# A change to a kernel

A Trainium2 kernel in Tile. Each change is traced through the code before it is run; then its result is given, and at the end why.

## The inputs

From the reference program:

~~~python
D_MODEL = 1024
BATCH = 1
SEQ = 512
DEPTH = 2
GRID_W = 64
CTX_LEN = 256
MIX_W = D_MODEL
FN_W = MIX_W // 4
FN_GROUPS = 4
FN_GD = FN_W // FN_GROUPS
NA_HD = 64
NA_W = 3 * MIX_W // 8
NA_HEADS = NA_W // NA_HD
NA_KH = 8
NA_KW = 16
GLA_HEADS = 4
GLA_V_W = MIX_W - FN_W - NA_W
GLA_DV = GLA_V_W // GLA_HEADS
GLA_QK_W = GLA_V_W // 2
GLA_DK = GLA_QK_W // GLA_HEADS
GLA_RANK = 16
GLA_GATE_NORM = 16.0
GLA_CHUNK = 64
ROPE_BASE = 10000.0
D_FF = ((8 * D_MODEL // 3 + 255) // 256) * 256
N_IN = FN_W + 3 * NA_W + 2 * GLA_QK_W + 2 * GLA_V_W + 2 * GLA_RANK
EPS = 1e-6
kernel_name = "hybrid_fnet_natten_gla_prefix_block"
F32 = jnp.float32
_drawn_inputs = setup_inputs
def setup_inputs(seed: int = 0) -> dict:
    key = jax.random.key(seed)
    ks = jax.random.split(key, 20)
    nrm = lambda k, shape, s: jax.random.normal(k, shape, F32) * s
    return {
        "x": nrm(ks[0], (BATCH, SEQ, D_MODEL), 1.0),
        "c": nrm(ks[1], (BATCH, D_MODEL), 1.0),
        "ctx": nrm(ks[2], (BATCH, CTX_LEN, D_MODEL), 1.0),
        "c_ctx": nrm(ks[3], (D_MODEL,), 1.0),
        "ada_w": nrm(ks[4], (DEPTH, D_MODEL, 6 * D_MODEL), 0.5 * D_MODEL ** -0.5),
        "ada_b": nrm(ks[5], (DEPTH, 6 * D_MODEL), 0.01),
        "norm_mix": 1.0 + nrm(ks[6], (DEPTH, D_MODEL), 0.02),
        "norm_ffn": 1.0 + nrm(ks[7], (DEPTH, D_MODEL), 0.02),
        "w_in": nrm(ks[8], (DEPTH, D_MODEL, N_IN), D_MODEL ** -0.5),
        "fnet_w": nrm(ks[9], (DEPTH, FN_W, FN_W), FN_W ** -0.5),
        "na_q_norm": 1.0 + nrm(ks[10], (DEPTH, NA_HD), 0.02),
        "na_k_norm": 1.0 + nrm(ks[11], (DEPTH, NA_HD), 0.02),
        "na_rpb": nrm(ks[12], (DEPTH, NA_HEADS, 2 * NA_KH - 1, 2 * NA_KW - 1), 0.1),
        "gla_alpha_w": nrm(ks[13], (DEPTH, 2, GLA_RANK, GLA_QK_W), GLA_RANK ** -0.5),
        "gla_alpha_b": nrm(ks[14], (DEPTH, 2, GLA_QK_W), 0.1),
        "gla_o_norm": 1.0 + nrm(ks[15], (DEPTH, GLA_DV), 0.02),
        "w_out": nrm(ks[16], (DEPTH, MIX_W, D_MODEL), MIX_W ** -0.5),
        "ffn_w1": nrm(ks[17], (DEPTH, D_MODEL, D_FF), D_MODEL ** -0.5),
        "ffn_w3": nrm(ks[18], (DEPTH, D_MODEL, D_FF), D_MODEL ** -0.5),
        "ffn_w2": nrm(ks[19], (DEPTH, D_FF, D_MODEL), D_FF ** -0.5),
    }
def setup_inputs(seed=0):
    import zlib
    import numpy as np
    out = dict(_drawn_inputs(seed))
    spreads = {}
    factors = {'ada_b': 3.68,
     'norm_mix': 7.434,
     'norm_ffn': 6.552,
     'na_q_norm': 8.0,
     'na_k_norm': 8.0,
     'na_rpb': 8.0,
     'gla_alpha_b': 7.155,
     'gla_o_norm': 8.0}
    for name, (base, spread) in spreads.items():
        noise = np.random.default_rng([zlib.crc32(name.encode()), seed]).standard_normal(out[name].shape)
        drawn = base * np.exp(spread * noise) if base else spread * noise
        out[name] = __import__('jax').numpy.asarray(drawn.astype(out[name].dtype))
    for name, factor in factors.items():
        out[name] = (out[name] * factor).astype(out[name].dtype)
    return out
~~~

## The kernel

This version passes the check below. Parts that the changes do not touch are left out, as marked.

~~~python
from contextlib import ExitStack
import numpy as np
import concourse.bacc as bacc
import concourse.bass as bass
import concourse.tile as tile
from concourse import mybir
from concourse.bass_utils import run_bass_kernel_spmd
F32 = mybir.dt.float32
F32R = mybir.dt.float32r
U32 = mybir.dt.uint32
AF = mybir.ActivationFunctionType
ALU = mybir.AluOpType
AX = mybir.AxisListType.X
PSUM = bass.MemoryType.PSUM
DM = 1024
KD = 8
TL, TC = 512, 256
DEPTH = 2
NFF = 22
EPS = 1e-6
NEG = -1e30
PACE = (((1,),(0,),(1,),(1,),(1,),(1,)),((0,),(1,),(1,),(0,)))
FF_PARTS = ((0, 8), (8, 15), (15, 22))
def _consts():
# ... lines 25 to 51 left out
    def dft(L):
        i = np.arange(L)
        th = 2 * np.pi * ((i[:, None] * i[None, :]) % L) / L
        return np.stack([np.cos(th), np.sin(th)]) / np.sqrt(L)
    c["dftc"] = dft(TC).reshape(2, 2, 128, TC).transpose(0, 2, 1, 3).astype(f)
    m = dft(TL)
    one = np.zeros((TL, 1))
# ... lines 59 to 78 left out
def _layout(inp):
    a = {k: np.asarray(v) for k, v in inp.items()}
    f = np.float32
    h = dict(_consts())
    kp = lambda w: w.reshape(KD, 128, -1).transpose(1, 0, 2)
    h["xt"] = kp(a["x"][0].T)
    h["cxt"] = kp(a["ctx"][0].T)
    h["cc"] = kp(np.stack([a["c"][0], a["c_ctx"]], 1))
    w = a["ada_w"].reshape(DEPTH, KD, 128, 3, 2048).transpose(0, 3, 1, 2, 4)
# ... lines 88 to 94 left out
    fx, nq, nk, nv, gq, gk, gv, gg, ga = np.split(w, pts[:-1], axis=2)
    tm = lambda z: z.reshape(DEPTH, 4, 2, 128, -1).transpose(0, 1, 3, 2, 4)
    h["wfx"] = tm(fx)
    h["wg0"] = tm(np.concatenate([gq, gk, ga], 2))
# ... lines 99 to 109 left out
    h["ogain"] = np.tile(a["gla_o_norm"], (1, 4)).reshape(DEPTH, 1, 384)
# ... lines 111 to 116 left out
    for i, (p, q) in enumerate(FF_PARTS):
        h[f"w2{i}"] = w[:, :, :, :, p:q]
    return {k: np.ascontiguousarray(v, dtype=f) for k, v in h.items()}
def hybrid_kernel(tc, d, out, dbg=None):
    nc = tc.nc
    ctx = ExitStack()
    V, S, G, T = nc.vector, nc.scalar, nc.gpsimd, nc.tensor
    def pool(stack, name, side=None, bufs=1, space=None):
        kw = {"space": space} if space is not None else {}
        if side:
            kw["side"] = side
        return stack.enter_context(tc.tile_pool(name=name, bufs=bufs, reuse_waits="tile", **kw))
    uid = [0]
    def mk(p, shape, dt=F32, tag=None, bufs=None):
        uid[0] += 1
        kw = {}
        if bufs:
            kw["bufs"] = bufs
        return p.tile(shape, dt, tag=tag or f"u{uid[0]}", name=f"{tag or 'u'}_{uid[0]}", **kw)
    def dump(name, ap):
        if dbg and name in dbg:
            nc.sync.dma_start(out=dbg[name], in_=ap)
    psp = pool(ctx, "psum", space=PSUM)
    PA = lambda: mk(psp, [128, 512], F32, "a", 3)
    PB = lambda: mk(psp, [128, 512], F32, "b", 2)
    PY = lambda: mk(psp, [128, 512], F32, "y", 1)
    PM = lambda: mk(psp, [128, 512], F32, "m", 2)
    turn = [0]
    def dense(kinds):
        turn[0] += 1
        return {"a": PA, "b": PB, "m": PM, "y": PY}[kinds[turn[0] % len(kinds)]]()
    def mm(o, l, r, start, stop):
        T.matmul(o, lhsT=l, rhs=r, start=start, stop=stop, skip_group_check=True)
    def mm3(o, lh, ll, rh, rl, start, stop):
        mm(o, lh, rh, start, False)
        mm(o, ll, rh, False, False)
        mm(o, lh, rl, False, stop)
    def tt(e, o, a, b, op):
        e.tensor_tensor(out=o, in0=a, in1=b, op=op)
    def stt(o, a, s, b, op0, op1):
        V.scalar_tensor_tensor(out=o, in0=a, scalar=s, in1=b, op0=op0, op1=op1)
    def act(o, i, f=AF.Identity, **kw):
        S.activation(out=o, in_=i, func=f, **kw)
    def split(src, h, l):
        act(h, src, AF.Copy)
        tt(V, l, src, h.bitcast(F32), ALU.subtract)
    cp = pool(ctx, "const", "left")
    def const(name, shape, dt=F32):
        t = mk(cp, shape, dt)
        nc.sync.dma_start(out=t, in_=d[name])
        return t
# ... lines 168 to 171 left out
    def open_x(name, ctx_too=True):
        st_ = ExitStack()
        xp = pool(st_, f"x{name}", "left")
        return st_, [mk(xp, [128, TL]) for _ in range(KD)], [mk(xp, [128, TC]) for _ in range(KD * ctx_too)]
    def load_x(xs, src):
        for k in range(KD):
            nc.sync.dma_start(out=xs[k], in_=src[:, k])
    xst, xl, xc = open_x("in")
    load_x(xl, d["xt"])
    c32 = mk(cp, [128, KD, 32])
    G.memset(c32, 0.0)
# ... lines 183 to 185 left out
    cu = mk(cp, [128, KD, 2])
    stt(cu, cth, 1.0, cin, ALU.add, ALU.mult)
    V.tensor_scalar(out=c32[:, :, 0:2], in0=cu, scalar1=0.5, scalar2=None, op0=ALU.mult)
    ident = const("ident", [128, 128])
    clock = [0]
    due = {}
    def later(lag, fn):
        due.setdefault(clock[0] + lag, []).append(fn)
    def tick():
        clock[0] += 1
        for fn in due.pop(clock[0], []):
            fn()
    def flush():
        while due:
            tick()
    modT = [mk(cp, [128, 2, 48]) for _ in range(DEPTH)]
    smod = [mk(cp, [128, 2, 2, KD]) for _ in range(DEPTH)]
    def ada_steps(l, qs, rawp, bufs, PS):
        chunks = [(q, k) for q in qs for k in range(KD)]
        def load(q, k):
            w = mk(rawp, [128, 4, 512], F32, "adaw", bufs)
            nc.sync.dma_start(out=w, in_=d["adaw"][3 * l + q - 1, k])
            return w
        nxt = load(*chunks[0])
        for n, (q, k) in enumerate(chunks):
            yield
# ... lines 212 to 214 left out
            for j in range(4):
                mm(ps[32 * j:32 * j + 32, :], c32[:, k, :], w[:, j, :], k == 0, k == KD - 1)
            if n + 1 < len(chunks):
                nxt = load(*chunks[n + 1])
            if k == KD - 1:
                ada_finish(l, q, ps, rawp, PS)
    def ada_finish(l, q, ps, rawp, PS):
        sb = mk(rawp, [128, 512], F32, "adas", 1)
        act(sb, ps, AF.Copy)
        tp = PS()
        for i in range(4):
            T.transpose(tp[:, 128 * i:128 * i + 128], sb[:, 128 * i:128 * i + 128], ident)
        v = tp.rearrange("p (i j s) -> p s i j", i=4, j=4)
        for s in range(2):
            tt(V, modT[l][:, s, 16 * q:16 * q + 16].rearrange("p (j i) -> p i j", i=4), v[:, s],
               adab[l][:, 16 * q:16 * q + 16].rearrange("p (j i) -> p i j", i=4), ALU.add)
            if q == 0:
                stt(smod[l][:, s, 0], modT[l][:, s, 8:16], 1.0, nmix[l], ALU.add, ALU.mult)
            if q == 2:
                stt(smod[l][:, s, 1], modT[l][:, s, 32:40], 1.0, nffn[l], ALU.add, ALU.mult)
    adab, nmix, nffn = [[mk(cp, [128, n]) for _ in range(DEPTH)] for n in (48, KD, KD)]
    def load_ada_consts(l):
        for lst, nm in ((adab, "adab"), (nmix, "nmix"), (nffn, "nffn")):
            nc.sync.dma_start(out=lst[l], in_=d[nm][l])
    drp = pool(ctx, "scratch", space=bass.MemoryType.DRAM)
    def ada_first(n, rawp, bufs):
        w = mk(rawp, [128, KD, 2, 128], F32, "adaw", bufs)
        nc.sync.dma_start(out=w, in_=d["ada0"][n])
        def products():
            ps = PA()
            for k in range(KD):
                for a in range(2):
                    g = 64 * a + 32 * (k % 2)
                    mm(ps[g:g + 32, 0:128], c32[:, k, :], w[:, k, a], k < 2, k >= KD - 2)
            sb = mk(rawp, [128, 128], F32, "adas", 2)
            act(sb, ps[:, 0:128], AF.Copy)
            return sb
        def finish(sb):
            tp = PA()
            T.transpose(tp[:, 0:128], sb, ident)
            v = tp[:, 0:128].rearrange("p (a r s) -> p s a r", a=2, r=2)
            red = mk(rawp, [128, 2, 2], F32, "adar", 2)
            V.tensor_reduce(out=red, in_=v[:, 0:2], op=ALU.add, axis=AX)
            tt(V, modT[0][:, :, n:16:8], red, adab[0][:, None, n:16:8].to_broadcast([128, 2, 2]), ALU.add)
            stt(smod[0][:, :, 0, n:n + 1], modT[0][:, :, 8 + n:9 + n], 1.0,
                nmix[0][:, None, n:n + 1].to_broadcast([128, 2, 1]), ALU.add, ALU.mult)
        return products, finish
    def norm_square(acc, xs, k, n, tp):
        if k == 0:
            act(acc, xs[0], AF.Square)
            return
        sq = mk(tp, [128, TL], F32, "nsq", 2)[:, :n]
        act(sq, xs[k], AF.Square)
        tt(G if n == TC else V, acc, acc, sq, ALU.add)
    def norm_acc(xs, n, tp):
        acc = mk(tp, [128, TL], F32, "nacc", 2)[:, :n]
        for k in range(KD):
            norm_square(acc, xs, k, n, tp)
        return acc, n
    def norm_stats(parts, tp):
        return norm_spread(norm_sums(parts, tp), tp)
    def norm_sums(parts, tp):
        acc, n = parts
        nt = n // 128
        sp = PA()
        for t in range(nt):
            mm(sp[:, t:t + 1], acc[:, 128 * t:128 * t + 128], ones[:, 0:1], t == 0, True)
        ms = mk(tp, [128, 4], F32, "nms", 2)
        V.tensor_scalar(out=ms[:, :nt], in0=sp[:, :nt], scalar1=1.0 / DM, scalar2=EPS, op0=ALU.mult, op1=ALU.add)
        rs = mk(tp, [128, 4], F32, "nrs", 2)
        tt(G, rs[:, :nt], ms[:, :nt], mhalf[:, :nt], ALU.pow)
        return rs, n
    def norm_spread(sums, tp):
        rs, n = sums
        rb = PA()
        for t in range(n // 128):
            dg = mk(tp, [128, 128], F32, "ndg", 4)
            V.tensor_scalar(out=dg, in0=ident, scalar1=rs[:, t:t + 1], scalar2=None, op0=ALU.mult)
            mm(rb[:, 128 * t:128 * t + 128], ones, dg, t == 0, True)
        return rb[:, :n]
    def norm_mod(items, tp):
        ts = [mk(tp, [128, TL], F32, "nt", 2)[:, :x.shape[-1]] for x, *_ in items]
        if items[0][4] is None:
            for t_, (x, sc, sh, h, _) in zip(ts, items):
                V.tensor_scalar(out=t_, in0=x, scalar1=sc, scalar2=sh, op0=ALU.mult, op1=ALU.add)
                split(t_, h[:, 0], h[:, 1])
            return
        for t_, (x, sc, sh, h, rb) in zip(ts, items):
            stt(t_, x, sc, rb, ALU.mult, ALU.mult)
            act(h[:, 0], t_, AF.Identity, bias=sh)
        for t_, (x, sc, sh, h, rb) in zip(ts, items):
            stt(h[:, 1], t_, sh, h[:, 0].bitcast(F32), ALU.add, ALU.subtract)
    def wraw(p, src, n, rb, cap):
        r = mk(p, [128, cap], F32, "raw", rb)[:, :n]
        nc.sync.dma_start(out=r, in_=src)
        return r
    def wsplit(p, r, shape, hb, cap, tag="whl"):
        n = int(np.prod(shape))
        hl = mk(p, [128, 2, cap], F32R, tag, hb)
        hh, ll = hl[:, 0, :n], hl[:, 1, :n]
        split(r, hh, ll)
        pat = {2: "p (a b) -> p a b", 3: "p (a b c) -> p a b c"}[len(shape)]
        kw = dict(zip("abc", shape))
        return hh.rearrange(pat, **kw), ll.rearrange(pat, **kw)
    def wload(p, src, shape, rb=2, hb=2, cap=None, tag="whl"):
        n = int(np.prod(shape))
        cap = cap or n
        return wsplit(p, wraw(p, src, n, rb, cap), shape, hb, cap, tag)
    def lconst(nm, l, shape):
        t = mk(cp, shape, F32, "l_" + nm, 1)
        src = d[nm][l]
        nc.sync.dma_start(out=t, in_=src.to_broadcast(shape) if nm == "ogain" else src)
        return t
    early = 0
    for l in range(DEPTH):
        last = l == DEPTH - 1
        ctx_q = not last
        tiles = [0, 1, 2, 3, 4, 5]
        qtiles = tiles if ctx_q else tiles[2:]
        scr = {n: mk(drp, [TL + TC, 384], F32, f"scr_{n}{l}") for n in "kvqg"}
        p1 = ExitStack()
        wp = pool(p1, f"w{l}", "right")
        hp = pool(p1, f"h{l}", "right")
        hc = [mk(hp, [128, 2, TC], F32R) for _ in range(KD)]
        hl = [mk(hp, [128, 2, TL], F32R) for _ in range(KD)]
        nst_ = ExitStack()
        np0 = pool(nst_, f"n{l}", "left")
        def item(xs, hs, s, rb, k):
            return xs[k], smod[l][:, s, 0, k:k + 1], modT[l][:, s, k:k + 1], hs[k], rb
        def modulate(xs, hs, s, rb):
            for k in range(KD):
                norm_mod([item(xs, hs, s, rb, k)], np0)
        def ht(k, part, i):
            if i < 2:
                return hc[k][:, part, 128 * i:128 * i + 128]
            return hl[k][:, part, 128 * i - 256:128 * i - 128]
        def wgroup(src, cols):
            return [wload(wp, src[i], (2, cols), 2, 5, 832) for i in range(4)]
        def token_major(ps, w, i, c0, k):
            wh, wl = w[k // 2]
            mm3(ps, ht(k, 0, i), ht(k, 1, i), wh[:, k % 2, c0:], wl[:, k % 2, c0:], k == 0, k == KD - 1)
        def first_projection():
            ada, raws, w, sb = [], [], [], {}
            def load(n):
                for _ in range(n):
                    if len(ada) == 3:
                        load_x(xc, d["cxt"])
                    ada.append(ada_first(len(ada), np0, 6))
                    if len(ada) == 1:
                        load_ada_consts(0)
                    if len(ada) % 2:
                        raws.append(wraw(wp, d["wg"][l, 0, len(raws)], 768, 2, 832))
            w_split = lambda: w.append(wsplit(wp, raws[len(w)], (2, 384), 5, 832))
            load(4)
            sums = norm_sums(norm_acc(xl, TL, np0), np0)
            sb[0] = ada[0][0]()
            rb, rbc = mk(np0, [128, TL], F32, "rb", 1), mk(np0, [128, TC], F32, "rbc", 1)
            ada[0][1](sb[0])
            spread = norm_spread(sums, np0)
            act(rb, spread, AF.Copy)
            ps = {i: p()[:, :384] for i, p in zip((2, 3, 4, 5, 0, 1), (PM, PM, PY, PB, PB, PA))}
            products = lambda tiles, ks: [token_major(ps[i], w, i, 0, k) for k in ks for i in tiles]
            accc = mk(np0, [128, TL], F32, "nacc", 2)[:, :TC]
            squared, modded, ready = 0, 0, []
            squares, mods = {2: 3, 3: 3, 4: 2}, {7: 4, 8: 4}
            for n in range(KD + 1):
                if 0 < n < KD:
                    ada[n][1](sb[n])
                if n + 1 < KD:
                    sb[n + 1] = ada[n + 1][0]()
                if n:
                    products((2, 3, 4, 5), (n - 1,))
                items = [item(xl, hl, 0, rb, n)] if n < KD else []
                new = list(range(modded, modded + mods.get(n, 0)))
                modded += len(new)
                items += [item(xc, hc, 1, rbc, k) for k in new]
                norm_mod(items[:1], np0)
                if n == 6:
                    spread = norm_spread(sumc, np0)
                if n % 2 == 0 and n < KD:
                    w_split()
                for z in range(1, len(items), 2):
                    norm_mod(items[z:z + 2], np0)
                for _ in range(squares.get(n, 0)):
                    norm_square(accc, xc, squared, TC, np0)
                    squared += 1
                if n == 5:
                    sumc = norm_sums((accc, TC), np0)
                products((0, 1), ready)
                ready = new
                if n == 6:
                    act(rbc, spread, AF.Copy)
                load(1 if len(ada) < KD else 0)
            products((0, 1), ready)
            return w, ps
        if l == 0:
            with tc.manual_schedule():
                w_first, ps_first = first_projection()
            load_ada_consts(1)
            tri = const("tri", [128, 4, 128])
            msk = const("msk", [128, 2, 128])
            ind = const("ind", [128, 2])
            rope = const("rope", [128, 4, 2, 48])
            d64 = const("d64", [128, 2, 128])
        else:
            with tc.high_priority(tc.cur_priority - early):
                rc_ = norm_stats(norm_acc(xc, TC, np0), np0)
            accl = norm_acc(xl, TL, np0)
            modulate(xc, hc, 1, rc_)
            w_first, ps_first = wgroup(d["wg"][l, 0], 384), {}
            for i in range(2):
                ps_first[i] = dense("mbmby")[:, :384]
                for k in range(KD):
                    token_major(ps_first[i], w_first, i, 0, k)
                accl = norm_spread(accl, np0) if i else norm_sums(accl, np0)
            modulate(xl, hl, 0, accl)
        nst_.close()
        xst.close()
        alpha = lconst("alpha", l, [33, 384])
        nag = lconst("nag", l, [128, 2])
        qg = mk(cp, [128, 1], F32, "qg", 1)
        stt(qg, nag[:, 0:1], 0.125, nag[:, 1:2], ALU.mult, ALU.mult)
        ogb = lconst("ogain", l, [128, 384])
        fnw = lconst("fnw", l, [128, 2, 256])
        tp = pool(p1, f"t{l}", "right")
        zst, gst, s1 = ExitStack(), ExitStack(), ExitStack()
        zp = pool(zst, f"z{l}", "left")
        gp = pool(gst, f"gla{l}", "left")
        s1p = pool(s1, f"gs{l}", "left")
        steps = ada_steps(0, (1, 2), s1p, 1, PA) if l == 0 else iter(())
        def group(src, cols, specs, evac, together=0, w=None, ps=None):
            w = w or wgroup(src, cols)
            ps = ps or {}
            for n, (i, c0) in enumerate(specs):
                if n == len(specs) - together:
                    for m, (j, cj) in enumerate(specs[n:]):
                        ps[j] = dense("mbmbya")[:, :cols - cj]
                    for k in range(KD):
                        for j, cj in specs[n:]:
                            token_major(ps[j], w, j, cj, k)
                if i not in ps:
                    ps[i] = dense("mbmby")[:, :cols - c0]
                    for k in range(KD):
                        token_major(ps[i], w, i, c0, k)
                tick()
                evac(i, ps[i])
                if i % 2:
                    next(steps, None)
        gqk = {}
        gv = {i: mk(gp, [128, 384], F32, f"gv{i}") for i in tiles}
        aT = mk(s1p, [33, 768])
        V.memset(aT[32:33, :], 1.0)
        def ev_qk(i, ps):
            gqk[i] = mk(gp, [128, 8, 48], F32, "gqk", 3)
            ga = mk(tp, [128, 32], F32, "ga", 3)
            if i >= 2:
                raw = mk(tp, [128, 8, 48], F32, "raw_qk", 1)
                act(raw.rearrange("p a b -> p (a b)"), ps[:, :384], AF.Copy)
                act(ga, ps[:, 384:416], AF.Copy)
                t = i - 2
                t1 = mk(tp, [128, 8, 48], F32, "rp1", 1)
                t2 = mk(tp, [128, 8, 48], F32, "rp2", 1)
                cb = rope[:, t, 0][:, None, :].to_broadcast([128, 8, 48])
                tt(G, t1, raw, cb, ALU.mult)
                r4 = raw.rearrange("p a (h u w) -> p a h u w", h=2, u=2)
                o4 = t2.rearrange("p a (h u w) -> p a h u w", h=2, u=2)
                s4 = rope[:, t, 1].rearrange("p (h u w) -> p h u w", h=2, u=2)
                for u in range(2):
                    tt(G, o4[:, :, :, u], r4[:, :, :, 1 - u],
                       s4[:, None, :, u].to_broadcast([128, 8, 2, 12]), ALU.mult)
                tt(G, gqk[i], t1, t2, ALU.add)
            else:
                c0 = 0 if ctx_q else 192
                act(gqk[i].rearrange("p a b -> p (a b)")[:, c0:], ps[:, 0:384 - c0], AF.Copy)
                act(ga, ps[:, 384 - c0:416 - c0], AF.Copy)
            def gate_T():
                tps = PA()
                T.transpose(tps[:32, 0:128], ga, ident)
                act(aT[0:32, 128 * i:128 * i + 128], tps[:32, 0:128], AF.Copy)
            later(1, gate_T)
            later(2, lambda: gate(i))
            later(4, lambda: decays(i))
            later(6, lambda: kvstate(i))
        both = [(i, 0) for i in tiles]
        qonly = [(i, 0) for i in qtiles]
        npad = 2
# ... lines 501 to 503 left out
        kin = {i: mk(gp, [128, 8, 64]) for i in qtiles}
        for t in kend + glp + list(qin.values()) + list(kin.values()):
            G.memset(t[:, :, 48:64], 0.0)
        st = {c: mk(gp, [128, 4, 96]) for c in range(12)}
        dec = mk(gp, [128, 6, 4, 2])
        v3 = lambda a: a.rearrange("p (a b) -> p a b", b=48)
        v4 = lambda a: a.rearrange("p (s a b) -> p s a b", s=2, a=4)
        p4 = lambda a: a[:, :, 0:48].rearrange("p (s a) b -> p s a b", s=2)
        def gate(i):
            zps = PA()[:, :384]
            mm(zps, aT[:, 128 * i:128 * i + 128], alpha, True, True)
            ab = mk(s1p, [128, 384], F32, "ab", 1)
            act(ab, zps, AF.Abs)
            act(ab, ab, AF.Exp, scale=-1.0)
            act(ab, ab, AF.Ln, bias=1.0)
            stt(glp[i % npad][:, :, 0:48], v3(zps), 0.0, v3(ab), ALU.min, ALU.subtract)
        def decays(i):
# ... lines 521 to 531 left out
            kb = gqk[i][:, 4:8][:, None].to_broadcast([128, 2, 4, 48])
            tt(V, p4(ke), kb, v4(ee), ALU.mult)
            if i in qtiles:
                bi = PA()[:, :384]
# ... lines 536 to 541 left out
                qb = gqk[i][:, 0:4][:, None].to_broadcast([128, 2, 4, 48])
                tt(V, p4(qin[i]), qb, v4(eb), ALU.mult)
                tt(V, p4(kin[i]), kb, v4(en), ALU.mult)
        def kvstate(i):
            ke = kend[i % npad]
            for ch in range(2):
                rows = slice(64 * ch, 64 * ch + 64)
                kv = PA()[:, :384]
                for dp in range(4):
                    for hh in range(2):
                        h = 2 * (dp % 2) + hh
                        mm(kv[64 * hh:64 * hh + 64, 96 * dp:96 * dp + 96], ke[rows, 2 * dp + hh],
                           gv[i][rows, 96 * h:96 * h + 96], dp == 0, True)
                act(st[2 * i + ch].rearrange("p a b -> p (a b)"), kv, AF.Copy)
        group(d["wg"][l, 0], 384, both if l else both[2:] + both[:2], lambda i, ps: act(gv[i], ps, AF.Copy),
              4 * l, w_first, ps_first)
        group(d["wg0"][l], 416, [(i, 0 if i in qtiles else 192) for i in tiles], ev_qk)
        order = [list(range(12)), [3, 2, 1, 0] + list(range(11, 3, -1))]
        prev = [{order[dr][n]: order[dr][n - 1] for n in range(1, 12)} for dr in range(2)]
        def headnorm(dst, ps):
            sq = mk(tp, [128, 384], F32, "hsq", 1)
            act(sq, ps, AF.Square)
            ss = mk(tp, [128, 6], F32, "hss", 2)
            V.tensor_reduce(out=ss, in_=sq.rearrange("p (h e) -> p h e", h=6), op=ALU.add, axis=AX)
            V.tensor_scalar(out=ss, in0=ss, scalar1=1.0 / 64, scalar2=EPS, op0=ALU.mult, op1=ALU.add)
            rs = mk(tp, [128, 6], F32, "hrs", 2)
            tt(G, rs, ss, mhalf[:, :6], ALU.pow)
            tt(V, dst.rearrange("p (h e) -> p h e", h=6), ps.rearrange("p (h e) -> p h e", h=6),
               rs[:, :, None].to_broadcast([128, 6, 64]), ALU.mult)
        def ev_scr(nm):
            def ev(i, ps):
                dst = mk(tp, [128, 384], F32, "nst", 2)
                if nm in "kq":
                    headnorm(dst, ps)
                elif nm == "v":
                    act(dst, ps, AF.Copy)
                else:
                    th = mk(tp, [128, 384], F32, "gth", 1)
                    act(th, ps, AF.Tanh, scale=0.5)
                    stt(th, th, 1.0, ps, ALU.add, ALU.mult)
                    tt(G, dst, th, ogb, ALU.mult)
                nc.sync.dma_start(out=scr[nm][128 * i:128 * i + 128], in_=dst)
            return ev
# ... lines 585 to 588 left out
        for n in range(1, 12):
            for dr in range(2):
                c, pr = order[dr][n], order[dr][n - 1]
                for pa in range(2):
                    dp = 2 * dr + pa
                    stt(st[c][:, dp], st[pr][:, dp], dec[:, c // 2, dp, c % 2:c % 2 + 1], st[c][:, dp],
                        ALU.mult, ALU.add)
        ze = [mk(zp, [128, 2, 258], F32R) for _ in range(2)]
        zo = [mk(zp, [128, 2, 256], F32R) for _ in range(2)]
        zc = [mk(zp, [128, 2, TC], F32R) for _ in range(2)] if ctx_q else None
        w = wgroup(d["wfx"][l], 256)
        for m in range(2):
            sl = slice(128 * m, 128 * m + 128)
            for (hs, n) in ((hc, TC), (hl, TL)):
                if hs is hc and not ctx_q:
                    continue
                ps = dense("mbmby")[:, :n]
# ... lines 606 to 608 left out
                tick()
                if hs is hc:
                    split(ps, zc[m][:, 0], zc[m][:, 1])
                    continue
                zf = mk(wp, [128, 832], F32, "raw", 2)[:, :TL]
                act(zf, ps, AF.Copy)
                fold = mk(wp, [128, 832], F32, "raw", 2)
                fe, fo = fold[:, 0:258], fold[:, 258:514]
                G.memset(fo[:, 0:1], 0.0)
                act(fe[:, 0:257:256], ps[:, 0:257:256], AF.Copy)
                tt(V, fe[:, 1:256], zf[:, 1:256], zf[:, 511:256:-1], ALU.add)
                tt(V, fo[:, 1:256], zf[:, 1:256], zf[:, 511:256:-1], ALU.subtract)
                split(fe[:, 0:257], ze[m][:, 0, 0:257], ze[m][:, 1, 0:257])
                split(fo, zo[m][:, 0], zo[m][:, 1])
        for _ in steps:
# ... lines 624 to 630 left out
        ygl = mk(yp, [128, 2, 3, TL], F32R)
        ygc = mk(yp, [128, 2, 3, TC], F32R) if ctx_q else None
        yfl = [mk(yp, [128, 2, TL], F32R) for _ in range(2)]
        yfc = [mk(yp, [128, 2, TC], F32R) for _ in range(2)] if ctx_q else None
        nap = pool(yst, f"nq{l}", "right")
        kn, vn, qn = {}, {}, {}
        def load_heads(p, nm, dst):
            grid = scr[nm][TC:].rearrange("(r c) f -> r c f", r=8)
            for j in range(6):
                if nm == "q" and j >= 4 and not ctx_q:
# ... lines 641 to 651 left out
        def features_of_heads(p, pr):
# ... lines 653 to 655 left out
            for src, dst, gain in ((kn, kt, None), (qn, qt, qg)):
                for (j0, nj) in ((0, 4), (4, 2)):
                    if src is qn and j0 and not ctx_q:
                        continue
                    sl = slice(128 * j0, 128 * (j0 + nj))
                    ps = PB()[:, :128 * nj]
                    for j in range(nj):
                        T.transpose(ps[:, 128 * j:128 * j + 128], src[j0 + j][:, cols], ident)
                    if gain is None:
                        split(ps, dst[:, 0, sl], dst[:, 1, sl])
                    else:
                        act(dst[:, 0, sl], ps, AF.Copy, scale=gain)
                        stt(dst[:, 1, sl], ps, gain, dst[:, 0, sl].bitcast(F32), ALU.mult, ALU.subtract)
            return qt, kt
# ... lines 670 to 677 left out
        NB = 2
        def out_tile(n, i):
# ... lines 680 to 683 left out
            for src, dst, sc in ((kin[i], kT, 1.0), (qin[i], qT, 48.0 ** -0.5)):
                ps = PB()
                for dp in range(4):
                    T.transpose(ps[:, 128 * dp:128 * dp + 128], src[:, 2 * dp:2 * dp + 2].rearrange("p a b -> p (a b)"),
                                ident)
                act(dst.rearrange("p a b -> p (a b)"), ps, AF.Copy, scale=sc)
            asum = mk(s2p, [128, 2, 2, 128], F32, "asum", NB)
            def scores_():
                am = [attm[n % 2], attb[n % 2]]
                for hh in range(2):
                    r = slice(64 * hh, 64 * hh + 64)
                    at = PA()
                    for dp in range(4):
                        mm(at[:, 128 * dp:128 * dp + 128], kT[r, dp], qT[r, dp], dp == 0, True)
                    for dr in range(2):
                        V.copy_predicated(am[dr][:, hh], msk[:, dr].bitcast(U32)[:, None].to_broadcast([128, 2, 128]),
                                          at[:, 256 * dr:256 * dr + 256].rearrange("p (a b) -> p a b", a=2))
                tt(G, asum, am[0], am[1], ALU.add)
            def outputs():
                sq = mk(s2p, [128, 384], F32, "osq", 1)
                oo = []
                for hh in range(2):
# ... lines 706 to 711 left out
                    for dr in range(2):
                        for pa in range(2):
                            dp = 2 * dr + pa
                            for ch in range(2):
                                c = 2 * i + ch
                                if c in prev[dr]:
                                    mm(o[64 * ch:64 * ch + 64, 96 * pa:96 * pa + 96],
                                       qT[r, dp, 64 * ch:64 * ch + 64], st[prev[dr][c]][r, dp], False, dr == 1)
                    act(sq[:, 192 * hh:192 * hh + 192], o, AF.Square)
                ss = mk(s2p, [128, 4], F32, "oss", 2)
                V.tensor_reduce(out=ss, in_=sq.rearrange("p (h e) -> p h e", h=4), op=ALU.add, axis=AX)
                V.tensor_scalar(out=ss, in0=ss, scalar1=4.0 / 96, scalar2=4.0 * EPS, op0=ALU.mult, op1=ALU.add)
                rs = mk(s2p, [128, 4], F32, "ors", 2)
                tt(G, rs, ss, mhalf[:, :4], ALU.pow)
                y = mk(s2p, [128, 384], F32, "oy", 2)
                for hh in range(2):
# ... lines 728 to 731 left out
                def to_features():
                    yt = PB()
                    for m in range(3):
                        T.transpose(yt[:, 128 * m:128 * m + 128], y[:, 128 * m:128 * m + 128], ident)
                    dst, t = (ygc, i) if i < 2 else (ygl, i - 2)
                    sl = slice(128 * t, 128 * t + 128)
                    split(yt[:, 0:384].rearrange("p (a b) -> p a b", a=3), dst[:, 0, :, sl], dst[:, 1, :, sl])
# ... lines 739 to 741 left out
        def fourier():
# ... lines 743 to 750 left out
            def features(t, parts, rows):
                ps = PY()
                for c, z in parts:
                    for k in range(2):
                        mm3(ps[:rows, 256 * c:256 * c + 256], z[k][:, 0, 128 * t:128 * t + rows],
                            z[k][:, 1, 128 * t:128 * t + rows], mw[:, 0, k, 256 * c:256 * c + 256],
                            mw[:, 1, k, 256 * c:256 * c + 256], k == 0 and c == 0, k == 1)
                n = 256 * len(parts)
                a = mk(fp, [128, 2, n], F32R, f"ab{n}", n // 256)
                split(ps[:rows, :n], a[:rows, 0, :n], a[:rows, 1, :n])
                return a
            if ctx_q:
                for t in range(2):
                    abt.append(features(t, ((0, zc), (1, zc)), 128))
                    yield
                ps = [PM()[:, :TC] for _ in range(2)]
                for c in range(2):
                    dh, dl = wload(fp, d["dftc"][c], (2, TC), 1, 2)
                    for t in range(2):
                        for m in range(2):
# ... lines 771 to 787 left out
            for m in range(2):
# ... lines 789 to 796 left out
                pe = mk(fp, [128, 258], F32, "pe", 1)
                act(pe[:, 0:256], ps[:, 0:256], AF.Copy)
                yy = mk(fp, [128, TL + 2], F32, "raw", 1)[:, :TL]
                act(yy[:, 0:257:256], ps[:, 0:257:256], AF.Copy)
                tt(V, yy[:, 1:256], pe[:, 1:256], ps[:, 257:512], ALU.add)
                tt(V, yy[:, 511:256:-1], pe[:, 1:256], ps[:, 257:512], ALU.subtract)
                split(yy, yfl[m][:, 0], yfl[m][:, 1])
                yield
# ... lines 805 to 816 left out
        def load_bias(p, h):
            bias[h] = bi = mk(p, [128, 3, 256], F32, "bias", 2)
            nc.sync.dma_start(out=bi[:, 0:2], in_=d["rpb"][l, h])
            G.memset(bi[:, 2], 0.0)
        for h in range(2):
            load_bias(nap, h)
        for _ in fn:
# ... lines 824 to 830 left out
        ynl = [mk(ynp, [128, 2, TL], F32R) for _ in range(3)]
        ync = [mk(ynp, [128, 2, TC], F32R) for _ in range(3)] if ctx_q else None
        wop = pool(yst, f"wo{l}", "right")
        xst, xl, xc = open_x(l, ctx_q)
        nst = ExitStack()
        np_ = pool(nst, f"na{l}", "left")
        load_heads(np_, "v", vn)
        if ctx_q:
            load_x(xc, d["cxt"])
        load_x(xl, xsrc if l else d["xt"])
        gm = lambda s, k: modT[l][:, s, 16 + k:17 + k]
        def wout(src, nk, streams, kinds, whole=False):
            nb, cap = (KD, 128 * nk) if whole else (2, 640)
            tag = "whl" + "w" * whole
            load = lambda m: wload(wop, src[m], (nk, 128), 2, nb, cap, tag)
            w = [load(m) for m in range(KD if whole else 1)]
            def product(m, ys, xs, s):
                wh, wl = w[m]
                ps = dense(kinds)[:, :xs[m].shape[-1]]
                for j in range(nk):
                    mm3(ps, wh[:, j], wl[:, j], ys[j][:, 0], ys[j][:, 1], j == 0, j == nk - 1)
                stt(xs[m], ps, gm(s, m), xs[m], ALU.mult, ALU.add)
            if whole:
                for n, st_ in enumerate(streams):
# ... lines 855 to 858 left out
            for m in range(KD):
                if m < KD - 1:
                    w.append(load(m + 1))
                for n, st_ in enumerate(streams):
                    product(m, *st_)
                    yield n == 0
        ya = lambda g, f: [g[:, :, j] for j in range(3)] + f
        both_x = lambda yc, yl: ([(yc, xc, 1)] if ctx_q else []) + [(yl, xl, 0)]
        wo = wout(d["woa"][l], 5, both_x(ya(ygc, yfc) if ctx_q else None, ya(ygl, yfl)), "m")
        for pr in range(3):
# ... lines 869 to 872 left out
            BI = {h: bias[h] for h in hds}
            qt, kt_ = first_heads[pr] if pr in first_heads else features_of_heads(np_ if pr % 2 else nap, pr)
            def scores(o, hh, q0, k, start, stop, qt=qt, kt_=kt_):
                r = slice(64 * hh, 64 * hh + 64)
                mm3(o, qt[r, 0, q0:q0 + 128], qt[r, 1, q0:q0 + 128], k(kt_[r, 0]), k(kt_[r, 1]), start, stop)
            def probs_T(p):
                ps = PB()
                for j in range(4):
                    T.transpose(ps[:, 128 * j:128 * j + 128], p[:, 128 * j:128 * j + 128], ident)
                pT = mk(np_, [128, 4, 128], F32, "pT", 3)
                turn[0] += 1
                if turn[0] % 2:
                    act(pT.rearrange("p a b -> p (a b)"), ps, AF.Copy)
                else:
                    V.tensor_copy(pT.rearrange("p a b -> p (a b)"), ps)
                return pT
            yl_ = [None]
            def local(b, pr=pr, hds=hds, BI=BI, scores=scores, yl_=yl_):
                P = {}
                for h in hds:
                    sp = PA()
                    if b < 3:
                        loc = lambda k: k[:, 128 * b:128 * b + 256]
                    else:
                        loc = lambda k: k[:, 0:512].rearrange("p (a b) -> p a b", a=4)[:, 0::3]
                    scores(sp[:, 0:256], h % 2, 128 * b, loc, True, True)
                    scores(sp[:, 256:512], h % 2, 128 * b, lambda k: k[:, 512:768], False, True)
                    mx = mk(np_, [128, 1], F32, "mx", 4)
                    s = mk(np_, [128, 512], F32, "s", 2)
                    v = 0 if b < 3 else 1
                    V.tensor_tensor_reduce(out=s.rearrange("p (a b) -> p a b", a=2),
                                           in0=sp.rearrange("p (a b) -> p a b", a=2),
                                           in1=BI[h][:, v::2 - v][:, 0:2], op0=ALU.add, op1=ALU.max,
                                           scale=1.0, scalar=-3e38, accum_out=mx)
                    nm = mk(np_, [128, 1], F32, "nm", 4)
# ... lines 908 to 914 left out
                def values():
# ... lines 916 to 918 left out
                    PT = {h: probs_T(P[h]) for h in hds}
# ... lines 920 to 929 left out
                    lo = ynl[pr][:, 1].rearrange("p (r c) -> p r c", r=8)
                    mid = lambda a: a[:, :, 8:56].rearrange("p r (b c) -> p r b c", b=3)
                    split(src, mid(hi), mid(lo))
                    src = yps[:, 384:512].rearrange("p (g r c) -> p g r c", g=2, r=8)
                    edge = lambda a: a.rearrange("p r (g c) -> p g r c", g=8)[:, 0::7]
                    split(src, edge(hi), edge(lo))
                later(1, values)
            def context(pr=pr, hds=hds, scores=scores):
                P = {}
                for h in hds:
                    sp = PA()
                    for t in range(2):
                        scores(sp[:, 256 * t:256 * t + 256], h % 2, 512 + 128 * t, lambda k: k[:, 512:768], t == 0, True)
                    s3 = sp.rearrange("p (a b) -> p a b", a=2)
                    nm = mk(np_, [128, 2], F32, "nmx", 4)
# ... lines 945 to 955 left out
                def values():
                    yps = PY()
                    for h in hds:
                        pT = probs_T(P[h])
                        hh = h % 2
                        for kt in range(2):
                            mm(yps[64 * hh:64 * hh + 64, 0:256], vn[4 + kt][:, 64 * h:64 * h + 64], pT[:, kt::2],
                               kt == 0, kt == 1)
                    split(yps[:, 0:256], ync[pr][:, 0], ync[pr][:, 1])
# ... lines 965 to 974 left out
        for _ in wo:
            pass
        half = lambda ts, h: [t[..., 256 * h:256 * h + 256] for t in ts]
        streams = both_x(ync, ynl) if ctx_q else [(half(ynl, h), half(xl, h), 0) for h in range(2)]
        for n, first in enumerate(wout(d["wob"][l], 3, streams, "mbmya", not ctx_q)):
            if n == 2:
# ... lines 981 to 986 left out
        tp = pool(p4_, f"ft{l}", "right")
        gpool = pool(p4_, f"fg{l}", "right")
        wp = pool(p4_, f"fw{l}", "right")
        hl = [mk(hp, [128, 2, TL], F32R) for _ in range(KD)]
        hc = [mk(hp, [128, 2, TC], F32R) for _ in range(KD)] if ctx_q else None
        nst_ = ExitStack()
        np0 = pool(nst_, f"fn{l}", "left")
        def modulate(xs, hs, s, rb):
            for k in range(KD):
                norm_mod([(xs[k], smod[l][:, s, 1, k:k + 1], modT[l][:, s, 24 + k:25 + k], hs[k], rb)], np0)
        def fload(src, n):
            return wload(wp, src, (n, 128), 3, (6 if last else 5), 1024)
        def w13(u):
            return [fload(d["w13"][l, u, :, wi], KD) for wi in range(2)]
        if ctx_q:
            first, second = (TC, xc, hc, 1, slice(0, TC)), (TL, xl, hl, 0, slice(0, TL))
        else:
            first, second = [(256, half(xl, h), half(hl, h), 0, slice(256 * h, 256 * h + 256)) for h in range(2)]
        with tc.high_priority(tc.cur_priority - early_w):
            W_first = [w13(u) for u in range(2)]
        with tc.high_priority(tc.cur_priority - early):
            rb = norm_stats(norm_acc(first[1], first[0], np0), np0)
        modulate(*first[1:4], rb)
        acc = norm_acc(second[1], second[0], np0)
# ... lines 1011 to 1015 left out
        ALL = "abmaybma"
        def up_psum(n):
            if n == TL:
                return dense(ALL), dense(ALL)
            bank = dense(ALL)
            return bank[:, :n], bank[:, n:2 * n]
        def up_k(n, ps, w, wi, hs, k):
            wh, wl = w[wi]
            mm3(ps[wi], wh[:, k], wl[:, k], hs[k][:, 0], hs[k][:, 1],
                k == 0 and (wi == 0 or n == TL), k == KD - 1)
        def gate_up(ps, g):
            n = g.shape[-1]
            t_ = mk(tp, [128, n], F32, f"ft{n}", 2)
            act(t_, ps[0], AF.Tanh, scale=0.5)
            stt(t_, t_, 1.0, ps[0], ALU.add, ALU.mult)
            stt(t_, t_, 0.5, ps[1], ALU.mult, ALU.mult)
            split(t_, g[:, 0], g[:, 1])
        def gated(n):
            gs[n].append(mk(gpool, [128, 2, n], F32R, f"g{n}", 16 if last else 8))
            return gs[n][-1]
        for pi, (f0, f1) in enumerate(FF_PARTS):
            gs = {n: [] for n, _, _, _ in streams}
            for f in range(f0, f1, 1 if pi else 2):
                pair = [f] if pi else [f, f + 1]
                W = W_first if f == 0 else [w13(u) for u in pair]
                if f == 0:
                    gt = {s: [gated(n) for _ in pair] for n, _, _, s in streams}
                    for n, xs, hs, s, sl in (first, second):
                        PS = [up_psum(n) for _ in pair]
# ... lines 1045 to 1075 left out
            for mc in range(4):
                W = [fload(d[f"w2{pi}"][l, mc, :, mi], nf) for mi in range(2)]
# ... lines 1078 to 1090 left out
        for _ in steps:
# ... lines 1092 to 1096 left out
_OUT = (128, KD, TL)
def kernel(**inputs):
    arrays = _layout(inputs)
    nc = bacc.Bacc("TRN2", target_bir_lowering=False, num_devices=1)
    d = {n: nc.dram_tensor(f"in_{n}", a.shape, F32, kind="ExternalInput").ap() for n, a in arrays.items()}
    out = nc.dram_tensor("out_t", _OUT, F32, kind="ExternalOutput").ap()
    with tile.TileContext(nc) as tc:
        hybrid_kernel(tc, d, out)
    r = run_bass_kernel_spmd(nc, [{f"in_{n}": a for n, a in arrays.items()}], core_ids=[0])
    o = r.results[0]["out_t"]
    return np.ascontiguousarray(o.transpose(2, 1, 0).reshape(1, TL, DM))
~~~

## The check

Each version is built for the chip and then run in the instruction-level simulator with its race detector on. The run must end, and the outputs must be finite and agree with the reference within bounds. A version can fail by a data race, a semaphore race, a deadlock, NaN or inf, wrong values, a read of memory that it has not written, or a refusal by the build. The simulator fills memory that was never written with NaN and refuses most reads of bytes that still belong to an earlier tile. Tile gives a tile its slot at its first write; tiles of one tag take their slots in the order in which the code first writes them, while other ready work may be reordered; a deadlock over slots is found when the kernel is built.

## Change 1, to the kernel above

~~~diff
--- before.py
+++ after.py
@@ -357,7 +357,7 @@
             ada, raws, w, sb = [], [], [], {}
             def load(n):
                 for _ in range(n):
-                    if len(ada) == 3:
+                    if len(ada) == 4:
                         load_x(xc, d["cxt"])
                     ada.append(ada_first(len(ada), np0, 6))
                     if len(ada) == 1:
@@ -369,14 +369,14 @@
             sums = norm_sums(norm_acc(xl, TL, np0), np0)
             sb[0] = ada[0][0]()
             rb, rbc = mk(np0, [128, TL], F32, "rb", 1), mk(np0, [128, TC], F32, "rbc", 1)
-            ada[0][1](sb[0])
             spread = norm_spread(sums, np0)
             act(rb, spread, AF.Copy)
+            ada[0][1](sb[0])
             ps = {i: p()[:, :384] for i, p in zip((2, 3, 4, 5, 0, 1), (PM, PM, PY, PB, PB, PA))}
             products = lambda tiles, ks: [token_major(ps[i], w, i, 0, k) for k in ks for i in tiles]
             accc = mk(np0, [128, TL], F32, "nacc", 2)[:, :TC]
             squared, modded, ready = 0, 0, []
-            squares, mods = {2: 3, 3: 3, 4: 2}, {7: 4, 8: 4}
+            squares, mods = {3: 2, 4: 3, 5: 3}, {6: 1, 7: 3, 8: 4}
             for n in range(KD + 1):
                 if 0 < n < KD:
                     ada[n][1](sb[n])
@@ -388,7 +388,8 @@
                 new = list(range(modded, modded + mods.get(n, 0)))
                 modded += len(new)
                 items += [item(xc, hc, 1, rbc, k) for k in new]
-                norm_mod(items[:1], np0)
+                if items:
+                    norm_mod(items[:1], np0)
                 if n == 6:
                     spread = norm_spread(sumc, np0)
                 if n % 2 == 0 and n < KD:
~~~

### Trace

1. The diff, hunk by hunk.
 - `load`: `load_x(xc, d["cxt"])` runs when `len(ada) == 4` rather than 3; touches the eight `xc` tiles and the sync DMA queue.
 - `ada[0][1](sb[0])` moves below `act(rb, spread, AF.Copy)`; touches the "a" PSUM tag (3 slots), `modT[0]` and `smod[0]` at k = 0.
 - `squares` becomes `{3: 2, 4: 3, 5: 3}`; touches `accc`, "nsq" and the first reads of `xc`.
 - `mods` becomes `{6: 1, 7: 3, 8: 4}`; touches `hc`, "nt", `rbc`, and the timing of `products((0, 1), ready)`.
 - `norm_mod(items[:1], np0)` gains an `if items:` guard.

2. Is `xc` still loaded, once, before its first read? `load(4)` enters with `len(ada)` = 0, 1, 2, 3, so the condition no longer fires there. At the end of n = 0, `load(1 if len(ada) < KD else 0)` enters with 4 and loads all eight tiles. The first reader is now `norm_square(accc, xc, 0, TC, np0)` at n = 3. The load precedes it in code, and Tile's dependency tracking supplies the wait.

3. Moved finish. "a" tiles in first-write order: sums `sp`, the `ps` of `ada[0][0]()`, `rb` of `norm_spread`, then `tp` of the finish. Does the fourth tile find a slot? It takes the one of `sp`, whose only reader is the `ms` `tensor_scalar`, issued earlier. `finish` reads `sb[0]`, already written, and `adab[0]`, `nmix[0]`, loaded inside `load(4)`. The first reader of `smod[0][:, :, 0, 0]` is `norm_mod` at n = 0, later than the new place. Closed by that order.

4. Squares. n = 3 does k = 0, 1; n = 4 does 2, 3, 4; n = 5 does 5, 6, 7: eight in all. k = 0 takes `act(acc, xs[0], AF.Square)`, so `accc` is initialised. At n = 5 the square loop stands above `sumc = norm_sums((accc, TC), np0)`, so the sum sees all eight. `sumc` exists before `norm_spread(sumc, np0)` at n = 6.

5. Counts of `mods`: 1 + 3 + 4 = 8, so every `hc[k]` gets written.
 - n = 0: `items` holds `xl` 0 alone.
 - n = 6: `items` = [`xl` 6, `xc` 0].
 - n = 7: `xl` 7 and `xc` 1, 2, 3, taken as one, two, one.
 - n = 8: `xc` 4 to 7, taken as one, two, one.
 No call takes more than two items, which fits the two "nt" slots. `items` is never empty, so the guard changes nothing.

6. Does the item at n = 6 find its norm factor? It is `item(xc, hc, 1, rbc, 0)`, with `rbc` as fifth element. Trip n = 6 in code order:
 - `norm_mod(items[:1], np0)` handles `xl` 6 with `rb`.
 - `spread = norm_spread(sumc, np0)` writes a PSUM tile, not `rbc`.
 - `w_split()` runs, as 6 is even.
 - `for z in range(1, len(items), 2)` runs with z = 1, and `norm_mod(items[1:3], np0)` executes `stt(t_, x, sc, rb, ALU.mult, ALU.mult)` with `rb` = `rbc`.
 - `products((0, 1), ready)` has `ready` empty.
 - only then does `if n == 6: act(rbc, spread, AF.Copy)` run.

7. Could something earlier write `rbc`? It is made by `mk(np0, [128, TC], F32, "rbc", 1)`, with a tag of its own and one buffer. The printed function has a single writer, the `act` at the end of n = 6. The `act(rb, spread, AF.Copy)` near the top writes the other tile, `rb`. `rbc` is local and is passed nowhere else before that.

8. Could scheduling put the write first? The trace turns a read that precedes a write into a write-after-read edge, so `act(rbc, ...)` must follow the `stt`. The block also runs under `tc.manual_schedule()`. Besides, a tile has its slot only from its first write, so at the read `rbc` owns no written bytes. In the old table the first `xc` item came at n = 7, after the write; moving one to n = 6 crosses it.

9. Remaining places. `ready` = [0] after n = 6, so `products((0, 1), [0])` runs at n = 7 and first writes `ps[1]`, an "a" tile. The n = 7 finish `tp` is the only other new "a" tile in that trip, and the n = 6 `spread` has been copied out, so slots suffice. `w[0]` was split at n = 0. `smod[0]` and `modT[0]` for k = 1, 2, 3 are done before n = 7. No second fault appears here.

10. Weighing: the load, the moved finish and the squares all hold. The n = 6 context item reads `rbc` before its only write, on every schedule. The forecast is a read of never-written memory; a NaN downstream, or a builder refusal of a read without a writer, would be the less likely labels for the same fault.

Verdict before the run: it reads memory that it has not written, or goes out of bounds (chance of passing: 3 in 100).

### Result

The version read memory that it had not written, or went out of bounds.

~~~text
RuntimeError: Attempt to read data for sbuf tensor rbc_74_213 (id: 73) accessed memory that's uninitialized
~~~

## Trying a fix

Step 6 found this: `rbc_74_213` (id 73) in the message is the `rbc` tile that the context item added at n = 6 reads before its only write. The factor is complete at `norm_spread(sumc, np0)`, so the copy belongs directly after it, keeping the new schedule.

~~~diff
--- before.py
+++ after.py
@@ -393,4 +393,5 @@
                 if n == 6:
                     spread = norm_spread(sumc, np0)
+                    act(rbc, spread, AF.Copy)
                 if n % 2 == 0 and n < KD:
                     w_split()
@@ -404,6 +405,4 @@
                 products((0, 1), ready)
                 ready = new
-                if n == 6:
-                    act(rbc, spread, AF.Copy)
                 load(1 if len(ada) < KD else 0)
             products((0, 1), ready)
~~~

The copy into `rbc` now precedes the item loop of n = 6, and `sumc` is ready from n = 5, so every context item reads written data. The copy waits only on products issued before it and frees its "a" slot sooner, so `ps[1]` still finds one at n = 7. No new tile appears. The remaining risk is a hidden slot or ordering fault around the earlier `products((0, 1), [0])`, which looks small. Chance of passing: 93 in 100.

The patched version passed the check.

The run confirms that writing `rbc` above the item loop cures the fault; the new tables, load place and moved finish stay and passed together, none tested alone, and the patched version was not run on a chip. In ScalarE's order `w_split()` at n = 6 now stands behind a ScalarE copy that waits for the `norm_spread` products. Between `w_split()` and the item loop, the copy would also precede its reader.

## Why change 1 failed

In an unrolled loop like this one, a read traced before the sole write of a tile cannot receive that write's value: the code's order alone decides this. In the passing kernel the same `act` stood at the end of n = 6, and `{7: 4, 8: 4}` protected it, since the first context item came one trip later.

A chip (not run) would be harmed: `hc[0]` would be scaled by leftover bytes, and `products((0, 1), ready)` feeds it into the context projections at n = 7. The code settles this.

The trace in hindsight. The forecast was right. Step 6 decided it by taking trip n = 6 in code order from `norm_mod(items[:1], np0)` on; step 7 excluded another writer, and step 8 excluded a rescue by reordering. Of the labels weighed in step 10, neither NaN nor a builder refusal came first, but the uninitialised read.

The failing run stopped there and said nothing about the values in the later trips. The patched version ran them with the same tables and passed, which agrees with the counts in steps 4 and 5 and with the slots in step 9. No deciding step rested on left-out lines.

To carry over. When a change moves a read earlier, for example through a schedule table of an unrolled loop, list the statements from its new place to its old one in code order and check that the write which each operand's value comes from still stands above the read.
